# A change to a kernel

A Trainium2 kernel in raw Bass. Each change is traced through the code before it is run; then its result is given, and at the end why.

## The inputs

From the reference program:

~~~python
D_MODEL = 1024
BATCH = 1
SEQ = 1024
DEPTH = 1
GRID_W = 64
CTX_LEN = 256
EPS = 1e-6
HY_WIDTH = D_MODEL // 2
HY_ORDER = 2
SHORT_CONV = 3
FILT_BANDS = 8
FILT_EMB = 1 + 2 * FILT_BANDS
FILT_HIDDEN = 64
DECAY_TARGET = 1e-2
FAST_DECAY_PCT = 0.3
SLOW_DECAY_PCT = 1.5
NA_HEADS = 8
NA_HEAD_DIM = 64
NA_WIDTH = NA_HEADS * NA_HEAD_DIM
NA_WIN_H = 8
NA_WIN_W = 16
NA_COL_BLOCK = 16
NA_COL_BAND = 32
N_EXPERTS = 16
EC_CAPACITY = 2
D_FF_EXPERT = 2816
COL_Q = 3 * HY_WIDTH
COL_K = COL_Q + NA_WIDTH
COL_V = COL_K + NA_WIDTH
COL_G_HY = COL_V + NA_WIDTH
COL_G_NA = COL_G_HY + D_MODEL
P_IN = COL_G_NA + D_MODEL
kernel_name = 'hybrid_hyena_natten_ec_dit_block'
~~~

The reference program's inputs, by name, type and shape:

~~~text
x: float32 [1, 1024, 1024]
c: float32 [1, 1024]
ctx: float32 [1, 256, 1024]
c_ctx: float32 [1024]
w_mod: float32 [1, 1024, 6144]
b_mod: float32 [1, 6144]
norm1_g: float32 [1, 1024]
norm2_g: float32 [1, 1024]
w_in: float32 [1, 1024, 5120]
b_in: float32 [1, 5120]
hy_short_w: float32 [1, 3, 1536]
hy_short_b: float32 [1, 1536]
hy_skip: float32 [1, 2, 512]
filt_w1: float32 [1, 17, 64]
filt_b1: float32 [1, 64]
filt_w2: float32 [1, 64, 64]
filt_b2: float32 [1, 64]
filt_w3: float32 [1, 64, 2048]
filt_freq: float32 [1, 64]
na_rpb: float32 [1, 8, 15, 31]
w_branch_hy: float32 [1, 512, 1024]
w_branch_na: float32 [1, 512, 1024]
w_out: float32 [1, 1024, 1024]
w_router: float32 [1, 1024, 16]
w_gate: float32 [1, 16, 1024, 2816]
w_up: float32 [1, 16, 1024, 2816]
w_down: float32 [1, 16, 2816, 1024]
final_g: float32 [1024]
~~~

## The kernel

This version passes the check below. Parts that the changes do not touch are left out, as marked.

~~~python
import math
from contextlib import ExitStack
import numpy as np
import concourse.bass as bass
from concourse import mybir
F32 = mybir.dt.float32
F32R = mybir.dt.float32r
U32 = mybir.dt.uint32
ALU = mybir.AluOpType
ACT = mybir.ActivationFunctionType
AX_X = mybir.AxisListType.X
P = 128
T = 1024
D = 1024
CTX = 256
W = T + CTX
KD = D // P
TT = T // P
NT = W // P
EPS = 1e-6
HY = 512
HEADS, HD = 8, 64
GRID_W = 64
ROWS = T // GRID_W
WIN_H, WIN_W = 8, 16
E_N, CAP, FF = 16, 128, 2816
# ... lines 27 to 29 left out
NEG = -1.0e30
C_NORM1, C_BIN, C_SW, C_SB, C_SKIP, N_PAR = 0, 8, 48, 84, 96, 104
UNIT = 256
CH_UNIT = UNIT // P
class Tally:
    def __init__(self, eng, sem):
        self.eng, self.sem, self.done, self.turn = eng, sem, 0, 0
    def inc(self, ins):
        ins.then_inc(self.sem, 1)
        self.done += 1
    def wait(self, but=0):
        self.eng.wait_ge(self.sem, self.turn + self.done - but)
    def then_wait(self, ins):
        self.inc(ins)
        self.wait()
    def enter(self, i, per):
        self.start, self.per = self.done, per
        self.turn = i * per
    def leave(self, turns):
        assert self.done - self.start == self.per, (self.done - self.start, self.per)
        self.done, self.turn = self.start + turns * self.per, 0
# ... lines 51 to 53 left out
    def sb(self, name, shape, dt=F32, side="left"):
        return self.ctx.enter_context(self.nc.sbuf_tensor(self.phase + name, shape, dt, side=side))
# ... lines 56 to 59 left out
def inverse_root(dve, dt, act_sqrt, var, root, inv, tmp):
    act_sqrt()
    dt.then_wait(dve.reciprocal(inv, root))
    dt.then_wait(dve.tensor_tensor(tmp, var, inv, ALU.mult))
    dt.then_wait(dve.tensor_tensor(tmp, tmp, inv, ALU.mult))
    dt.then_wait(dve.tensor_scalar(tmp, tmp, -0.5, 1.5, ALU.mult, ALU.add))
    dt.then_wait(dve.tensor_tensor(inv, inv, tmp, ALU.mult))
def modulate_and_norm(nc, sems, a, keep):
    h_hi, h_lo, par, ident = keep["h_hi"], keep["h_lo"], keep["par"], keep["ident"]
    NC = 6 * D // 512
    with ExitStack() as ctx:
# ... lines 71 to 99 left out
        with nc.Block() as block:
            @block.sync
            def _(sp):
                for n, (name, lo, hi) in enumerate((("norm1_g", C_NORM1, C_BIN), ("b_in", C_BIN, C_SW),
                                                    ("hy_short_w", C_SW, C_SB), ("hy_short_b", C_SB, C_SKIP),
                                                    ("hy_skip", C_SKIP, N_PAR))):
                    sp.dma_start(par_rows[lo:hi, :], a[name]).then_inc(rows_in, 16)
                sp.dma_start(ident[:], a["ident"]).then_inc(rows_in, 16)
# ... lines 108 to 116 left out
                sp.dma_start(x_raw[:, 0:TT, :], a["x"].rearrange("(t p) d -> p t d", p=P)).then_inc(x_in, 16)
                sp.dma_start(x_raw[:, TT:NT, :], a["ctx"].rearrange("(t p) d -> p t d", p=P)).then_inc(x_in, 16)
# ... lines 119 to 122 left out
            def _(pe):
                pe.sem_inc(mod_done, 2)
                pe.wait_ge(rows_in, 6 * 16)
                pe.transpose(ps_col[:, 0:N_PAR], par_rows[:], ident[0:N_PAR, 0:N_PAR]).then_inc(par_done, 1)
# ... lines 127 to 142 left out
                for n, (k, g) in enumerate(fills):
                    t0, nt, _ = groups[g]
# ... lines 145 to 151 left out
            def _(act):
# ... lines 153 to 173 left out
            def _(dve):
# ... lines 175 to 179 left out
                with dve.Fori(0, NC // 2) as i:
                    for s in range(2):
                        dve.wait_ge(mod_done, 2 * i + s + 3)
                        dve.tensor_tensor(mod_row[:, 2 * i + s, :], ps_mod[0:2, s, :], mod_row[:, 2 * i + s, :],
                                          ALU.add).then_inc(mod_row_ready, 1)
# ... lines 185 to 188 left out
                for j in range(2):
                    ins = dve.scalar_tensor_tensor(out=scale_col[:, j, :], in0=col[:, 1, j, :], scalar=1.0,
# ... lines 191 to 193 left out
                dve.tensor_scalar(var[:], ss[:], 1.0 / D, EPS, ALU.mult, ALU.add).then_inc(var_ready, 1)
# ... lines 195 to 198 left out
                for n, (k, g) in enumerate(fills):
                    t0, nt, _ = groups[g]
                    cols = slice(t0 * P, (t0 + nt) * P)
                    dve.wait_ge(full_ready, n + 1)
                    dve.tensor_tensor(h_lo[:, k, cols], h_full[:, n % 2, 0:nt * P], h_hi[:, k, cols].bitcast(F32),
                                      ALU.subtract).then_inc(lo_done, 1)
SEG_HY, SEG_Q, SEG_K, SEG_V, SEG_G = (0, 6), (6, 2), (8, 2), (10, 2), (12, 8)
N_UNITS = P_IN // UNIT
def project(nc, sems, a, keep, v_tok):
    h_hi, h_lo, par = keep["h_hi"], keep["h_lo"], keep["par"]
    with ExitStack() as ctx:
# ... lines 210 to 231 left out
        with nc.Block() as block:
            @block.sync
            def _(sp):
                src = a["w_in"].rearrange("(k p) (u n) -> u p k n", p=P, n=UNIT)
                u_d = a["u_d"].rearrange("(c p) t -> c p t", p=P)
                qk_d = a["qk_d"].rearrange("(c p) t -> c p t", p=P)
                g_d = a["g_d"].rearrange("(c p) t -> c p t", p=P)
                def load(u, s):
                    sp.wait_ge(lo_ready, u + 1)
                    sp.dma_start(w_raw[:, s], src[u]).then_inc(w_in[s], 16)
# ... lines 242 to 245 left out
                def store_stage(n, dst, c0, cols):
                    for c in range(CH_UNIT):
                        sp.wait_ge(evacuated, n + (5 if cols == W else 2 * c + 2) + 8)
                        sp.dma_start(dst[c0 + c, :, 0:cols], stage[:, c, 0:cols]).then_inc(stored[c], 16)
# ... lines 250 to 276 left out
            def _(pe):
# ... lines 278 to 280 left out
                def latents(s, n, n8):
                    for c in range(CH_UNIT):
                        banks = [(n8 + 2 * c + th) % 8 for th in range(2)]
                        pe.wait_ge(evacuated, n + 2 * c + 2)
                        for k in range(KD):
                            hi, lo = (w[:, s, k, c * P:(c + 1) * P] for w in (w_hi, w_lo))
# ... lines 287 to 300 left out
                for s in range(2):
# ... lines 302 to 306 left out
                    for c in range(CH_UNIT):
                        for k in range(KD):
                            for x, (w, h) in enumerate(((w_hi, h_hi), (w_hi, h_lo), (w_lo, h_hi))):
                                mm = pe.matmul(ps[:, n % 8, c * CTX:(c + 1) * CTX], w[:, s, k, c * P:(c + 1) * P],
                                               h[:, k, T:W], start=(k == 0 and x == 0), stop=(k == KD - 1 and x == 2))
# ... lines 312 to 314 left out
                for s in range(2):
                    begin(SEG_V[0] + s)
                    for tp in range(NT // 2):
                        n = n_v + 5 * s + tp
                        pe.wait_ge(evacuated, n + 1)
                        for t in range(2):
                            o = ps[:, n % 8, t * UNIT:(t + 1) * UNIT]
                            tok = slice((2 * tp + t) * P, (2 * tp + t + 1) * P)
                            pe.matmul(o, ones[:], bv_row[:, s * UNIT:(s + 1) * UNIT], start=True, stop=False)
                            for k in range(KD):
                                for x, (w, h) in enumerate(((w_hi, h_hi), (w_lo, h_hi), (w_hi, h_lo))):
# ... lines 326 to 333 left out
            def _(act):
                act.sem_inc(evacuated, 8)
                def split(s, i, before):
# ... lines 337 to 339 left out
                    act.activation(w_hi[:, s], w_raw[:, s], ACT.Copy).then_inc(hi_ready, 1)
# ... lines 341 to 343 left out
                def own_bias(c, ch, count):
                    act.activation(bias[:, c:c + 1], par[:, bass.ds(C_BIN + ch, 1)], ACT.Copy).then_inc(bias_ready, 1)
# ... lines 346 to 359 left out
                for s in range(2):
                    n = n_q + 4 * s
                    split(1 - s, (SEG_Q[0] + s + 1) // 2, n)
                    for c in range(CH_UNIT):
                        ch = CH_UNIT * s + c
                        act.wait_ge(stored[c], 16 * (7 + s))
                        for th in range(2):
                            evacuate(n, n % 8, stage[:, c, th * 512:(th + 1) * 512], ACT.Identity,
                                     q_bias[:, ch:ch + 1], HD ** -0.5)
                            n += 1
                for s in range(2):
# ... lines 371 to 379 left out
                    for c in range(CH_UNIT):
                        ins = act.activation(stage[:, c, T:W], ps[:, n % 8, c * CTX:(c + 1) * CTX],
                                             ACT.Identity, bias=biases[c])
                    ins.then_inc(evacuated, 1)
                for s in range(2):
                    split(1 - s, (SEG_V[0] + s + 1) // 2, n_v + 5 * s)
                    for tp in range(NT // 2):
                        n = n_v + 5 * s + tp
                        act.wait_ge(z_done, n + 5)
                        act.activation(v_tok[:, 2 * tp:2 * tp + 2, s * UNIT:(s + 1) * UNIT],
                                       ps[:, n % 8, :].rearrange("p (t c) -> p t c", t=2), ACT.Copy
# ... lines 391 to 407 left out
            def _(dve):
# ... lines 409 to 411 left out
                dt.inc(dve.memset(z_pad[:, :, 0:1], 0.0))
                dt.inc(dve.memset(z_pad[:, :, T + 1:T + 2], 0.0))
                dve.memset(ones[:], 1.0).then_inc(const_ready, 1)
                dve.tensor_scalar(q_bias[:], par[:, C_BIN + 12:C_BIN + 16], HD ** -0.5, None, ALU.mult
                                  ).then_inc(const_ready, 1)
                dt.wait()
                def split(u, s):
                    dve.wait_ge(hi_ready, u + 1)
                    dve.tensor_tensor(w_lo[:, s], w_raw[:, s], w_hi[:, s].bitcast(F32), ALU.subtract
                                      ).then_inc(lo_ready, 1)
                split(0, 0)
                with dve.Fori(0, SEG_HY[1] // 2) as i:
                    dt.enter(i, 8)
                    for s in range(2):
                        split(2 * i + s + 1, 1 - s)
                        for c in range(CH_UNIT):
                            ch = 4 * i + 2 * s + c
                            def w(j):
                                return par[:, bass.ds(C_SW + 12 * j + ch, 1)]
                            dve.wait_ge(evacuated, 2 * ch + 2 + 8)
                            dve.wait_ge(stored[c], 16 * (2 * i + s + 1))
                            dt.then_wait(dve.tensor_scalar(conv[:, c], z_pad[:, c, 1:T + 1], w(1),
                                                           par[:, bass.ds(C_SB + ch, 1)], ALU.mult, ALU.add))
                            dt.then_wait(dve.scalar_tensor_tensor(out=conv[:, c], in0=z_pad[:, c, 0:T], scalar=w(0),
                                                                  in1=conv[:, c], op0=ALU.mult, op1=ALU.add))
                            dve.scalar_tensor_tensor(out=conv[:, c], in0=z_pad[:, c, 2:T + 2], scalar=w(2),
                                                     in1=conv[:, c], op0=ALU.mult, op1=ALU.add
                                                     ).then_inc(conv_ready, 1)
                    dt.leave(SEG_HY[1] // 2)
                for u in range(SEG_Q[0] + 1, SEG_G[0] + 1):
                    split(u, u % 2)
                with dve.Fori(0, SEG_G[1] // 2 - 1) as i:
                    for s in range(2):
                        split(SEG_G[0] + 2 * i + s + 1, 1 - s)
                split(N_UNITS - 1, 1)
def key_rows(i):
    rs = [min(max(r - WIN_H // 2, 0), ROWS - WIN_H) for r in (2 * i, 2 * i + 1)]
    return rs[0], rs[1] + WIN_H - rs[0]
T_ROWS = 14
T_MIN = -6
HALF = P // 2
CTX0 = 5 * P
def attend(nc, sems, a, keep, v_tok, na_t):
# ... lines 455 to 464 stand in the diff
        mask = m.sb("mask", [P, GRID_W])
        score = m.sb("score", [P, 2, (WIN_H + 1) * GRID_W])
        prob = m.sb("prob", [P, 2, CTX0 + CTX])
# ... lines 468 to 488 stand in the diff
            if n % 2:
                out.append((4, r0 // 2 + 4))
            return out
# ... lines 492 to 537 stand in the diff
                        if 2 <= s <= UNITS + 1:
                            n = s - 2
                            pe.wait_ge(copied_a, UNITS * j + n + 2)
# ... lines 541 to 577 stand in the diff
                                           bias=top[:, n % 2, 2:3], accum_out=sums[:, n % 4, 0:1])
                            act.activation(prob[:, n % 2, CTX0:CTX0 + CTX], ps_s[:, n % 2, w:w + CTX], ACT.Exp,
                                           bias=top[:, n % 2, 2:3], accum_out=sums[:, n % 4, 1:2]).then_inc(exps, 1)
# ... lines 581 to 610 stand in the diff
                            bias = edged[:, hh] if rows > WIN_H else table[:, hh, first:first + WIN_H]
                            dve.wait_ge(scored, UNITS * j + n + 2)
                            dt.inc(dve.reduce_max(top[:, n % 2, 1:2], ps_s[:, n % 2, w:w + CTX], AX_X))
                            dt.then_wait(dve.tensor_tensor_reduce(score[:, n % 2, 0:w], ps_s[:, n % 2, 0:w],
                                                                 bias.rearrange("p r c -> p (r c)"), 1.0, -3.0e38,
                                                                 ALU.add, ALU.max, top[:, n % 2, 0:1]))
                            dve.tensor_scalar(top[:, n % 2, 2:3], top[:, n % 2, 0:1], top[:, n % 2, 1:2], -1.0,
                                              ALU.max, ALU.mult).then_inc(max_ready, 1)
                        if 1 <= s <= UNITS:
                            n = s - 1
                            dve.wait_ge(turned, UNITS * j + n + 3)
# ... lines 622 to 641 stand in the diff
NB = T // BLK
TWO_PI_HI = 6.28125
TWO_PI_LO = 2.0 * math.pi - TWO_PI_HI
ROUND = 1.5 * 2.0 ** 23
HALF_C = HY // 2
PASSES = 4
def hyena(nc, sems, a, keep, y_t):
    par, ident = keep["par"], keep["ident"]
    with ExitStack() as ctx:
        m = Maker(nc, ctx, "hyena_")
        feats = m.sb("feats", [FEMB, T])
        w1 = m.sb("w1", [FEMB, FC])
        w2 = m.sb("w2", [FC, FC])
        w3 = m.sb("w3", [P, 4 * HY])
        mlp_col = m.sb("mlp_col", [FC, 5])
        h2 = m.sb("h2", [P, T])
        dft = m.sb("dft", [P, 2, 4, P])
        idft = m.sb("idft", [P, 4, BLK])
        decay = m.sb("decay", [P, 2, 2, HALF_C])
        seg = m.sb("seg", [P, 2, 2, 2, HALF_C])
        win = m.sb("win", [P, 2, 2, NB, 4, HALF_C])
        u_tok = m.sb("u_tok", [P, TT, HALF_C])
        uf = m.sb("uf", [P, 2, NB, 4, HALF_C])
        arg, turns, h1 = (uf[0:FC, 1, x].rearrange("p a b -> p (a b)") for x in range(3))
        yf = m.sb("yf", [P, 2, 4, HALF_C])
        cross = m.sb("cross", [P, 4, HALF_C])
        t1, t2 = m.sb("t1", [P, 4, HALF_C]), m.sb("t2", [P, 4, HALF_C])
        gate = m.sb("gate", [P, 2, 2, BLK])
        ps_a = m.psum("ps_a", [P, 4, 512])
        ps_tap = m.psum("ps_tap", [P, 2, 512])
        ps_out = m.psum("ps_out", [P, 2, 512])
        consts_in, mlp_ps, mlp_arg, mlp_sin, v_in = (
            sems(n) for n in ("hy_consts_in", "mlp_ps", "mlp_arg", "mlp_sin", "v_in"))
        a_done, a_used, tap_done, tap_used, out_done, out_used, y_ready = (
            sems(n) for n in ("a_done", "a_used", "tap_done", "tap_used", "out_done", "out_used", "yf_ready"))
# ... lines 677 to 680 left out
        for q in range(PASSES):
            for i in range(NB):
                a_order += [("seg", q, i, pl) for pl in range(4)] + [("turn", q, i)]
                if i % 2:
                    a_order += [("input", q, i // 2, pl) for pl in range(4)]
        a_at = {what: n for n, what in enumerate(a_order)}
# ... lines 687 to 689 left out
        with nc.Block() as block:
            @block.sync
            def _(sp):
                for dst, name in ((feats[:], "feats"), (w1[:], "filt_w1"), (w2[:], "filt_w2"), (w3[0:FC, :], "filt_w3"),
                                  (mlp_col[:, 0:3], "filt_cols"), (dft[:], "dft"), (idft[:], "idft")):
                    sp.dma_start(dst, a[name]).then_inc(consts_in, 16)
# ... lines 696 to 714 left out
            def _(pe):
# ... lines 716 to 744 left out
                for p in range(-1, PASSES):
                    q = p + 1
                    for i in range(NB):
                        if q < PASSES:
# ... lines 749 to 760 left out
                            to = bank(("turn", q, i))
                            for t in range(2):
                                for c in range(2):
                                    mm = pe.transpose(to[:, (2 * t + c) * P:(2 * t + c + 1) * P],
                                                      y_t[:, 2 * h + c, (2 * i + t) * P:(2 * i + t + 1) * P], ident[:])
                            mm.then_inc(a_done, 1)
                            if i % 2:
                                pe.wait_ge(a_used, a_at["turn", q, i] + 1)
# ... lines 769 to 786 left out
            def _(act):
# ... lines 788 to 790 left out
                for n, what in enumerate(a_order):
                    kind, q, i = what[0:3]
                    h, src = q % 2, ps_a[:, n % 4, :].rearrange("p (x c) -> p x c", x=2)
# ... lines 794 to 802 left out
                    act.activation(out, src, ACT.Copy).then_inc(a_used, 1)
            @block.vector
            def _(dve):
# ... lines 806 to 809 left out
                for layer in range(2):
                    dt.then_wait(dve.tensor_tensor(mlp_col[:, 3 + layer:4 + layer], mlp_col[:, 0:1],
                                                   mlp_col[:, 1 + layer:2 + layer], ALU.mult))
                for layer in range(2):
# ... lines 814 to 817 left out
                    dt.wait()
                    dt.then_wait(dve.tensor_scalar(turns, arg, 1.0 / (2.0 * math.pi), ROUND, ALU.mult, ALU.add))
                    dt.then_wait(dve.tensor_scalar(turns, turns, -ROUND, None, ALU.add))
                    dt.then_wait(dve.scalar_tensor_tensor(out=arg, in0=turns, scalar=-TWO_PI_HI, in1=arg,
                                                          op0=ALU.mult, op1=ALU.add))
                    dt.then_wait(dve.scalar_tensor_tensor(out=arg, in0=turns, scalar=-TWO_PI_LO, in1=arg,
# ... lines 824 to 826 left out
                def decayed(q, i):
# ... lines 828 to 831 left out
                    for s in range(2):
                        dve.wait_ge(tap_done, 2 * (NB * q + i) + s + 1)
                        ins = dve.tensor_tensor(
                            seg[:, i % 2, s], ps_tap[:, s, :].rearrange("p (d c) -> p d c", d=2),
                            decay[:, i % 2, s, :].unsqueeze(1).broadcast_to([P, 2, HALF_C]), ALU.mult)
                        if i == 0 and s == 0:
                            dt.then_wait(ins)
                            ins = dve.memset(seg[0:1, 0, 0, 1, :], 0.0)
                        ins.then_inc(tap_used, 1)
                def products(p, i):
# ... lines 842 to 845 left out
                    for j in range(NB):
# ... lines 847 to 852 left out
                        else:
                            dt.wait(1)
                            dt.inc(dve.tensor_tensor(t1[:].rearrange(planes, e=2), re, u, ALU.mult))
                            dt.wait(1)
                            dt.inc(dve.tensor_tensor(t2[:].rearrange(planes, e=2), im, u, ALU.mult))
                            dt.wait(1)
                            dt.inc(dve.tensor_tensor(y, y, t1[:], ALU.add))
                            dt.wait(1)
                            dt.inc(dve.tensor_tensor(cross[:], cross[:], t2[:], ALU.add if i >= j else ALU.subtract))
                    dt.wait()
# ... lines 863 to 865 left out
                    dt.wait()
                    dve.sem_inc(y_ready, 1)
                def gated(p, i):
# ... lines 869 to 876 left out
                    dt.wait()
                    pair = y_t[:, 2 * h:2 * h + 2, i * BLK:(i + 1) * BLK]
                    dve.tensor_tensor(pair, pair, gate[:, i % 2], ALU.mult).then_inc(out_used, 1)
                for p in range(-1, PASSES):
# ... lines 881 to 888 left out
                    if q < PASSES:
                        h = q % 2
                        dve.wait_ge(a_used, PER_A * (q + 1))
                        for b in range(NB - 1, 0, -1):
# ... lines 893 to 896 left out
                            dt.wait()
# ... lines 898 to 900 left out
                        dt.wait()
                    if p >= 0:
                        gated(p, NB - 1)
def merge(nc, sems, a, y_t, na_t, m_t):
    with ExitStack() as ctx:
# ... lines 906 to 910 left out
        part = m.sb("part", [P, 2, 2, 512])
# ... lines 912 to 916 left out
        with nc.Block() as block:
            @block.sync
            def _(sp):
# ... lines 920 to 931 left out
            def _(pe):
                pe.sem_inc(branched, 4)
                pe.wait_ge(in_lo_ready, 8)
                with pe.Fori(0, KD // 2) as i:
                    for s in range(2):
                        pe.wait_ge(bl_ready, 2 * i + s + 3)
                        for th in range(2):
                            n = 2 * s + th
                            pe.wait_ge(merged, 4 * i + n + 1)
                            for b in range(2):
                                for k in range(4):
                                    hi, lo = b_hi[:, s, b, k, :], b_lo[:, s, b, k, :]
# ... lines 944 to 949 left out
            def _(act):
                def split(s, i, d):
                    act.wait_ge(w_in[s], 32 * i + 32)
                    act.wait_ge(branched, 2 * d + 2)
                    act.activation(b_hi[:, s], b_raw[:, s], ACT.Copy).then_inc(bh_ready, 1)
                for b, src in enumerate((y_t, na_t)):
                    for k in range(4):
                        act.activation(in_hi[:, b, k, :], src[:, k, :], ACT.Copy).then_inc(in_hi_ready, 1)
# ... lines 958 to 961 left out
            def _(dve):
# ... lines 963 to 965 left out
                for b, src in enumerate((y_t, na_t)):
                    for k in range(4):
                        dve.wait_ge(in_hi_ready, 4 * b + k + 1)
                        dve.tensor_tensor(in_lo[:, b, k, :], src[:, k, :], in_hi[:, b, k, :].bitcast(F32),
                                          ALU.subtract).then_inc(in_lo_ready, 1)
# ... lines 971 to 974 left out
                def gated(i, s):
                    for th in range(2):
# ... lines 977 to 983 left out
                        dt.wait()
# ... lines 985 to 996 left out
def project_out(nc, sems, a, keep, m_t, logits):
    ident = keep["ident"]
    with ExitStack() as ctx:
# ... lines 1000 to 1011 left out
        ps_o = m.psum("ps_o", [P, 2, D])
# ... lines 1013 to 1017 left out
        wo_hi, wo_lo, m_split, projected, x1_ready, squared, var_ready, rooted, normed, turned, copied, routed = (
# ... lines 1019 to 1021 left out
        with nc.Block() as block:
            @block.sync
            def _(sp):
                w = a["w_out"].rearrange("(k p) n -> k p n", p=P)
                mod = a["mod_d"]
                for k in range(KD):
                    sp.wait_ge(wo_lo, k + 1)
                    sp.dma_start(w_raw[:, k % 2], w[k]).then_inc(wo_in[k % 2], 16)
                    if k == 1:
                        for dst, at in ((g1_row, 2 * D), (shift_row, 3 * D), (scale_row, 4 * D)):
                            sp.dma_start(dst[:], bass.AP(mod.tensor, at, [[0, P], [1, D]])).then_inc(rows_in, 16)
# ... lines 1033 to 1054 left out
                for s in range(2):
                    sp.wait_ge(stored[s], 32 * (TT // 2 + 1))
            @block.tensor
            def _(pe):
                pe.sem_inc(projected, 2)
                pe.sem_inc(turned, 2)
# ... lines 1061 to 1072 left out
                def route(t, s):
# ... lines 1074 to 1077 left out
                    mm.then_inc(turned, 1)
# ... lines 1079 to 1094 left out
            def _(act):
                act.sem_inc(copied, 1)
                for k in range(KD):
                    act.wait_ge(wo_in[k % 2], 16 * (k // 2 + 1))
                    act.activation(w_hi[:, k, :], w_raw[:, k % 2, :], ACT.Copy).then_inc(wo_hi, 1)
                act.wait_ge(x1_ready, 2)
                with act.Fori(0, TT // 2) as i:
                    for s in range(2):
# ... lines 1103 to 1108 left out
                        act.wait_ge(turned, t + 3)
                        act.wait_ge(routed, t + 1)
                        act.activation(h2_t[:].rearrange("p k q -> p (k q)"), ps_h[:], ACT.Copy).then_inc(copied, 1)
            @block.vector
            def _(dve):
# ... lines 1114 to 1120 left out
                dt.then_wait(dve.scalar_tensor_tensor(out=scale_row[:], in0=scale_row[:], scalar=1.0, in1=gain_row[:],
# ... lines 1122 to 1125 left out
                def split(t, s):
                    src = m_t[:, :, bass.ds(t * P, P)] if not isinstance(t, int) else m_t[:, :, t * P:(t + 1) * P]
                    dve.wait_ge(projected, t + 1)
                    dt.then_wait(dve.tensor_scalar(m_hi[:, s], src, 1.0, None, ALU.mult))
                    dve.tensor_tensor(m_lo[:, s], src, m_hi[:, s].bitcast(F32), ALU.subtract).then_inc(m_split, 1)
                def residual(t, s, i):
                    dve.wait_ge(projected, t + 3)
                    dve.wait_ge(stored[s], 32 * i + 32)
                    dt.then_wait(dve.tensor_tensor(x1[:, s], ps_o[:, s], g1_row[:], ALU.mult))
                    dve.wait_ge(xt_in[s], 16 * i + 16)
                    dve.tensor_tensor(x1[:, s], x1[:, s], x_in[:, s], ALU.add).then_inc(x1_ready, 1)
                    dve.wait_ge(squared, t + 1)
                    st = [stat[:, s, x:x + 1] for x in range(5)]
                    dve.tensor_scalar(st[1], st[0], 1.0 / D, EPS, ALU.mult, ALU.add).then_inc(var_ready, 1)
                    inverse_root(dve, dt, lambda: dve.wait_ge(rooted, t + 1), st[1], st[2], st[3], st[4])
                    dve.wait_ge(turned, t + 1)
                    dt.then_wait(dve.scalar_tensor_tensor(out=h2[:, s], in0=x1[:, s], scalar=st[3], in1=scale_row[:],
                                                          op0=ALU.mult, op1=ALU.mult))
                    dve.tensor_tensor(h2[:, s], h2[:, s], shift_row[:], ALU.add).then_inc(normed, 1)
# ... lines 1145 to 1155 left out
UNITS = []
# ... lines 1157 to 1164 left out
PARTS = 3
assert N_U % RAW == 0 and N_U % PARTS == 0
LAST_OF = {(name, c): u for u, (name, c, q, parts) in enumerate(UNITS) if q == parts - 1}
def unit_source(a, e, u):
# ... lines 1169 to 1173 left out
    rows = KD // parts
    return a["w_" + name].rearrange("e (k p) n -> e p k n", p=P)[e][:, rows * q:rows * (q + 1), at:at + w]
def unit_view(slot, u):
    name, c, _, parts = UNITS[u]
    return slot.rearrange("p (r n) -> p r n", r=2 if name == "down" else KD // parts)
def choose(nc, sems, a, keep, logits, raw, raw_in, gate_col, idx_col):
    ident = keep["ident"]
    with ExitStack() as ctx:
# ... lines 1182 to 1185 left out
        rows = m.sb("rows", [E_N, T])
# ... lines 1187 to 1193 left out
        with nc.Block() as block:
            @block.sync
            def _(sp):
# ... lines 1197 to 1199 left out
            def _(act):
# ... lines 1201 to 1203 left out
            def _(pe):
# ... lines 1205 to 1210 left out
                pe.transpose(ps_c[:, 1, 0:E_N], where_f[:], ident[0:E_N, 0:E_N]).then_inc(best_turned, 1)
            @block.vector
            def _(dve):
# ... lines 1214 to 1216 left out
                dt.then_wait(dve.reduce_max(top[:], lg, AX_X))
                dve.tensor_tensor(aff[:], lg, wide(top), ALU.subtract).then_inc(shifted, 1)
                dve.wait_ge(exped, 1)
                dt.then_wait(dve.reduce_sum(total[:], aff[:], AX_X))
                dt.then_wait(dve.reciprocal(inv[:], total[:]))
                dve.tensor_tensor(aff[:], aff[:], wide(inv), ALU.mult).then_inc(aff_ready, 1)
                dve.wait_ge(aff_turned, 1)
                dt.then_wait(dve.tensor_copy(rows[:], ps_r[0:E_N, :]))
                for r in range(CAP // 8):
                    eight = slice(8 * r, 8 * r + 8)
                    dt.then_wait(dve.max(best[:, eight], rows[:]))
# ... lines 1228 to 1230 left out
                    dt.wait()
# ... lines 1232 to 1235 left out
def experts(nc, sems, a, keep, raw, raw_in, gate_col, idx_col):
    ident = keep["ident"]
    with ExitStack() as ctx:
# ... lines 1239 to 1252 left out
        hi_ready, lo_ready, used, silu_done, multiplied, turned_h, h_high, h_parts = (
# ... lines 1254 to 1257 left out
        N_C = len(CHUNKS)
# ... lines 1259 to 1273 left out
        with nc.Block() as block:
            @block.sync
            def _(sp):
                sp.dma_start(g2_row[:], bass.AP(a["mod_d"].tensor, 5 * D, [[0, P], [1, D]])).then_inc(g2_in, 16)
# ... lines 1278 to 1288 left out
            def _(pool):
# ... lines 1290 to 1297 left out
                for e in range(E_N):
                    gather(e + 1)
                    pool.wait_ge(y_ready, e + 2)
                    pool.indirect_dma_start(acc, bass.IndirectOffsetOnAxis(ap=idx_col[:, e:e + 1], axis=0), y[:], None,
                                            compute_op=ALU.add).then_inc(scattered, 16)
# ... lines 1303 to 1305 left out
            def _(pe):
                pe.sem_inc(used, 3)
# ... lines 1308 to 1320 left out
                def unit(e, u):
                    name, c, q, parts = UNITS[u]
                    w = CHUNKS[c][1]
                    hi, lo = (unit_view(x[:, u % PARTS], u) for x in (w_hi, w_lo))
                    pe.wait_ge(lo_ready, N_U * e + u + 1 + RAW)
                    if name == "down":
# ... lines 1327 to 1330 left out
                        for r in range(2):
                            f = 2 * q + r
                            ht = [x[:, c % 2, f, :] for x in (ht_hi, ht_lo)]
                            first, last = c == 0 and f == 0, c == N_C - 1 and f == w // P - 1
# ... lines 1335 to 1338 left out
                    else:
# ... lines 1340 to 1342 left out
                        rows = KD // parts
# ... lines 1344 to 1348 left out
                    mm.then_inc(used, 1)
# ... lines 1350 to 1366 left out
            def _(act):
                act.sem_inc(silu_done, 2)
                def high_x(count):
                    half = count[1]
                    act.wait_ge(turned_x, count[0] + 1)
                    act.activation(xt_hi[:, 4 * half:4 * half + 4, :], ps_x[:].rearrange("p (k q) -> p k q", q=P),
                                   ACT.Copy).then_inc(x_high, 1)
# ... lines 1374 to 1394 left out
            def _(dve):
# ... lines 1396 to 1433 left out
def last_norm(nc, sems, a, out):
    with ExitStack() as ctx:
# ... lines 1436 to 1444 left out
        with nc.Block() as block:
            @block.sync
            def _(sp):
                src, dst = a["acc_d"].rearrange("(t p) d -> t p d", p=P), out[0].rearrange("(t p) d -> t p d", p=P)
# ... lines 1449 to 1456 left out
            def _(act):
# ... lines 1458 to 1465 left out
            def _(dve):
# ... lines 1467 to 1475 left out
def program(nc, a, out):
    with ExitStack() as ctx:
        m = Maker(nc, ctx)
        sems = m.sem
# ... lines 1480 to 1482 left out
        keep = {"ident": m.sb("identity", [P, P]), "par": m.sb("par", [P, N_PAR])}
        with ExitStack() as mixer:
            with ExitStack() as values:
                with ExitStack() as projection:
# ... lines 1487 to 1490 left out
                    v_tok = Maker(nc, values).sb("v_tok", [P, NT, 512], side="right")
# ... lines 1492 to 1512 left out
def laid_out(inputs):
# ... lines 1514 to 1521 left out
    rpb = np.pad(x["na_rpb"][0], ((0, 0), (0, 0), (48, P - 48 - (2 * WIN_W - 1))))
# ... lines 1523 to 1537 left out
    turn = np.arange(BLK)[:, None, None] * (f[None] + 0.5) * (2.0 * math.pi / (2 * BLK))
# ... lines 1539 to 1555 left out
~~~

## The check

Each version is built for the chip and then run in the instruction-level simulator with its race detector on. The run must end, and the outputs must be finite and agree with the reference within bounds. A version can fail by a data race, a semaphore race, a deadlock, NaN or inf, wrong values, a read of memory that it has not written, or a refusal by the build. The simulator fills memory that was never written with NaN and refuses most reads of bytes that still belong to an earlier tile. The race detector takes semaphore waits and drains, with what follows from them, as order. Queue order serves between TensorE's matmuls and transposes, except in the row-tile case below; on another engine it does not order a compute instruction's write after an earlier compute instruction's read, whatever the distance. It also counts as data races, when nothing orders them, two engines on one PSUM bank and 32-partition quadrant, reads included; two matmuls from different row tiles of one tiling mode into one bank and quadrant; and two Pool instructions in which different Q7 cores both read or both write the same 16 partitions, the cores being counted from each operand's start partition. A wait on an engine's compute instruction covers its earlier compute instructions. Most reads of SBUF or PSUM bytes last written under another tensor's name are refused, padding included.

## Change 1, to the kernel above

~~~diff
--- before.py
+++ after.py
@@ -455,10 +455,10 @@
     ident = keep["ident"]
     with ExitStack() as ctx:
         m = Maker(nc, ctx, "attn_")
-        q_raw = m.sb("q_raw", [P, T])
-        k_raw = m.sb("k_raw", [P, W])
-        q_hi, q_lo = m.sb("q_hi", [P, T], F32R), m.sb("q_lo", [P, T], F32R)
-        k_hi, k_lo = m.sb("k_hi", [P, W], F32R), m.sb("k_lo", [P, W], F32R)
+        q_raw = m.sb("q_raw", [P, 2, T])
+        k_raw = m.sb("k_raw", [P, 2, W])
+        q_two = m.sb("q_two", [P, 2, T], F32R)
+        k_hi, k_lo = m.sb("k_hi", [P, 2, W], F32R), m.sb("k_lo", [P, 2, W], F32R)
         t_raw = m.sb("t_raw", [P, 2, T_ROWS, GRID_W])
         table = m.sb("table", [P, 2, T_ROWS, GRID_W])
         edged = m.sb("edged", [P, 2, WIN_H + 1, GRID_W])
@@ -468,21 +468,21 @@
         prob_t = m.sb("prob_t", [P, 2, 7, P])
         top = m.sb("top", [P, 2, 3])
         sums = m.sb("sums", [P, 4, 4])
-        na = m.sb("na", [P, 2, P])
+        na = m.sb("na", [P, TT, P])
         ps_s = m.psum("ps_s", [P, 2, 1024])
         ps_t = m.psum("ps_t", [P, 2, 512])
         ps_o = m.psum("ps_o", [P, 2, 512])
         qk_in, t_in, mask_in = (sems(n) for n in ("qk_in", "t_in", "mask_in"))
-        qk_hi, qk_lo, tables, scored, max_ready, exps, turned = (
-            sems(n) for n in ("qk_hi", "qk_lo", "tables", "scored", "max_ready", "exps", "turned"))
+        q_high, k_high, q_split, k_split, tables, scored, max_ready, exps, turned = (
+            sems(n) for n in ("q_high", "k_high", "q_split", "k_split", "tables", "scored", "max_ready", "exps", "turned"))
         copied_a, copied_b, filled, used, step, zeros = (
             sems(n) for n in ("copied_a", "copied_b", "filled", "used", "c_dve_step", "zeros"))
         PAIRS, UNITS, STEPS = HEADS // 2, 2 * TT, 2 * TT + 4
         FILLS = UNITS + TT
         def f_unit(n):
-            return n + max(n - 1, 0) // 2
+            return n + max(n - TT - 2, 0)
         def f_turn(i):
-            return min(3 * i + 3, FILLS - 1)
+            return min(UNITS, i + TT + 3) + i
         def blocks(i):
             r0, n = key_rows(i)
             out = [(b, r0 // 2 + b) for b in range(n // 2)]
@@ -492,46 +492,55 @@
         with nc.Block() as block:
             @block.sync
             def _(sp):
-                qk = a["qk_d"].rearrange("(w j p) t -> w j p t", w=2, p=P)
+                qk = a["qk_d"].rearrange("(w g p) t -> w g p t", w=2, p=HD)
                 sp.dma_start(mask[:], a["na_mask"]).then_inc(mask_in, 16)
-                for j in range(PAIRS):
-                    sp.wait_ge(qk_lo, j + 1)
-                    sp.dma_start(q_raw[:], qk[0, j][:, 0:T]).then_inc(qk_in, 16)
-                    sp.dma_start(k_raw[:], qk[1, j]).then_inc(qk_in, 16)
-                    sp.wait_ge(tables, j + 1)
-                    rpb = a["rpb"]
-                    for hh in range(2):
-                        for half in range(2):
-                            src = bass.AP(rpb.tensor, ((2 * j + hh) * 15 + 1 - half) * P + 1,
-                                          [[1, GRID_W], [P, T_ROWS], [1, GRID_W]])
-                            sp.dma_start(t_raw[half * HALF:(half + 1) * HALF, hh], src).then_inc(t_in, 16)
+                rpb = a["rpb"]
+                for g in range(HEADS):
+                    hh = g % 2
+                    if g >= 2:
+                        sp.wait_ge(k_split, g - 1)
+                        sp.wait_ge(q_split, g - 1)
+                    for half in range(2):
+                        rows = slice(half * HALF, (half + 1) * HALF)
+                        sp.dma_start(q_raw[rows, hh], qk[0, g][:, 0:T]).then_inc(qk_in, 16)
+                        sp.dma_start(k_raw[rows, hh], qk[1, g]).then_inc(qk_in, 16)
+                    if g >= 2:
+                        sp.wait_ge(tables, g - 1)
+                    for half in range(2):
+                        src = bass.AP(rpb.tensor, (g * 15 + 1 - half) * P + 1, [[1, GRID_W], [P, T_ROWS], [1, GRID_W]])
+                        sp.dma_start(t_raw[half * HALF:(half + 1) * HALF, hh], src).then_inc(t_in, 16)
+                sp.wait_ge(qk_in, 64 * HEADS)
+                sp.wait_ge(t_in, 32 * HEADS)
+                sp.sem_inc(qk_in, 64)
+                sp.sem_inc(t_in, 32)
             @block.tensor
             def _(pe):
                 pe.sem_inc(scored, 1)
                 pe.sem_inc(turned, 2)
                 pe.sem_inc(filled, 2)
                 with pe.Fori(0, PAIRS) as j:
-                    pe.wait_ge(qk_lo, j + 2)
                     for s in range(STEPS):
                         if s < UNITS:
-                            i, hh = s // 2, s % 2
+                            i, hh = s % TT, s // TT
                             r0, rows = key_rows(i)
-                            part = slice(hh * HALF, (hh + 1) * HALF)
+                            if i == 0:
+                                pe.wait_ge(k_split, 2 * j + hh + 1)
+                                pe.wait_ge(q_split, 2 * j + hh + 1)
                             cols = [(0, r0 * GRID_W, 512), (512, T, CTX)]
                             if rows > WIN_H:
                                 cols = [(0, r0 * GRID_W, 512), (512, r0 * GRID_W + 512, GRID_W), (576, T, CTX)]
                             pe.wait_ge(exps, UNITS * j + s + 1)
                             for o, c, w in cols:
-                                for x, (q, k) in enumerate(((q_hi, k_hi), (q_hi, k_lo), (q_lo, k_hi))):
-                                    mm = pe.matmul(ps_s[:, s % 2, o:o + w], q[part, i * P:(i + 1) * P],
-                                                   k[part, c:c + w], start=(x == 0), stop=(x == 2))
+                                for x, k in enumerate((k_hi, k_lo)):
+                                    mm = pe.matmul(ps_s[:, s % 2, o:o + w], q_two[:, hh, i * P:(i + 1) * P],
+                                                   k[:, hh, c:c + w], start=(x == 0), stop=(x == 1))
                             mm.then_inc(scored, 1)
                         if 1 <= s <= UNITS:
                             n = s - 1
                             pe.wait_ge(exps, UNITS * j + n + 3)
                             pe.wait_ge(copied_a, UNITS * j + n + 1)
                             pe.wait_ge(copied_b, UNITS * j + n + 1)
-                            for b, _ in blocks(n // 2) + [(5, 0), (6, 0)]:
+                            for b, _ in blocks(n % TT) + [(5, 0), (6, 0)]:
                                 mm = pe.transpose(ps_t[:, b // 4, (b % 4) * P:(b % 4 + 1) * P],
                                                   prob[:, n % 2, b * P:(b + 1) * P], ident[:])
                             mm.then_inc(turned, 1)
@@ -541,37 +550,46 @@
                             pe.wait_ge(copied_b, UNITS * j + n + 2)
                             f = f_unit(n)
                             pe.wait_ge(used, FILLS * j + f + 1)
-                            todo = blocks(n // 2) + [(5, TT), (6, TT + 1)]
+                            todo = blocks(n % TT) + [(5, TT), (6, TT + 1)]
                             for x, (b, tile) in enumerate(todo):
                                 mm = pe.matmul(ps_o[:, f % 2, 0:HD], prob_t[:, n % 2, b, :],
-                                               v_tok[:, tile, bass.ds(j * P + (n % 2) * HD, HD)],
+                                               v_tok[:, tile, bass.ds(j * P + n // TT * HD, HD)],
                                                start=(x == 0), stop=(x == len(todo) - 1))
                             mm.then_inc(filled, 1)
-                        if s >= 4 and s % 2 == 0:
-                            i = s // 2 - 2
+                        if s >= TT + 4:
+                            i = s - TT - 4
                             f = f_turn(i)
-                            pe.wait_ge(used, FILLS * j + max(f_unit(2 * i + 1) + 3, f + 1))
-                            pe.transpose(ps_o[:, f % 2, 0:P], na[:, i % 2, :], ident[:]).then_inc(filled, 1)
+                            pe.wait_ge(used, FILLS * j + max(f_unit(TT + i) + 3, f + 1))
+                            pe.transpose(ps_o[:, f % 2, 0:P], na[:, i, :], ident[:]).then_inc(filled, 1)
             @block.scalar
             def _(act):
                 act.sem_inc(exps, 2)
                 act.sem_inc(copied_b, 1)
                 act.wait_ge(zeros, 1)
+                def high(hh, which):
+                    dst, src, done = ((q_two, q_raw, q_high), (k_hi, k_raw, k_high))[which]
+                    act.activation(dst[:, hh], src[:, hh], ACT.Copy).then_inc(done, 1)
+                act.wait_ge(qk_in, 64)
+                high(0, 0)
+                high(0, 1)
                 with act.Fori(0, PAIRS) as j:
-                    act.wait_ge(qk_in, 32 * j + 32)
-                    act.wait_ge(scored, UNITS * j + 1)
-                    act.activation(q_hi[:], q_raw[:], ACT.Copy)
-                    act.activation(k_hi[:], k_raw[:], ACT.Copy).then_inc(qk_hi, 1)
                     for s in range(UNITS + 1):
+                        if s in (1, TT + 1):
+                            nh = s // TT
+                            act.wait_ge(qk_in, 64 * (2 * j + nh) + 128)
+                            act.wait_ge(scored, UNITS * j + TT * nh + 1)
+                            high(1 - nh, 0)
+                        if s in (3, TT + 3):
+                            high(1 - s // TT, 1)
                         if s >= 1:
                             n = s - 1
-                            lo = 4 if key_rows(n // 2)[1] > WIN_H else 5
+                            lo = 4 if key_rows(n % TT)[1] > WIN_H else 5
                             act.wait_ge(turned, UNITS * j + n + 3)
                             act.wait_ge(filled, FILLS * j + (f_unit(n - 2) + 3 if n >= 2 else 2))
                             act.activation(prob_t[:, n % 2, lo:7, :], ps_t[:, 1, (lo - 4) * P:3 * P].rearrange(
                                 "p (b q) -> p b q", q=P), ACT.Copy).then_inc(copied_b, 1)
                         if s < UNITS:
-                            n, w = s, key_rows(s // 2)[1] * GRID_W
+                            n, w = s, key_rows(s % TT)[1] * GRID_W
                             act.wait_ge(max_ready, UNITS * j + n + 1)
                             act.wait_ge(turned, UNITS * j + n + 1)
                             act.activation(prob[:, n % 2, 0:w], score[:, n % 2, 0:w], ACT.Exp,
@@ -581,30 +599,37 @@
             @block.vector
             def _(dve):
                 dt = Tally(dve, step)
-                dve.sem_inc(qk_lo, 1)
-                dve.sem_inc(tables, 1)
                 dve.sem_inc(copied_a, 1)
                 dve.sem_inc(used, 2)
                 dve.memset(prob[:, :, 9 * GRID_W:CTX0], 0.0).then_inc(zeros, 1)
+                dve.memset(edged[0:HALF, :, WIN_H], NEG)
+                dve.memset(edged[HALF:P, :, 0], NEG)
                 dve.wait_ge(mask_in, 16)
+                def low_q(g, hh):
+                    dve.wait_ge(q_high, g + 1)
+                    dve.tensor_tensor(q_two[HALF:P, hh], q_raw[HALF:P, hh], q_two[HALF:P, hh].bitcast(F32),
+                                      ALU.subtract).then_inc(q_split, 1)
+                def low_k(g, hh):
+                    dve.wait_ge(k_high, g + 1)
+                    dve.tensor_tensor(k_lo[:, hh], k_raw[:, hh], k_hi[:, hh].bitcast(F32), ALU.subtract
+                                      ).then_inc(k_split, 1)
+                def make_table(g, hh):
+                    dve.wait_ge(t_in, 32 * g + 32)
+                    dt.then_wait(dve.tensor_tensor(table[:, hh], t_raw[:, hh, :, ::-1], mask[:].unsqueeze(1).broadcast_to(
+                        [P, T_ROWS, GRID_W]), ALU.add))
+                    for part, first in ((slice(0, HALF), 0), (slice(HALF, P), 1)):
+                        src = table[part, hh, first - WIN_H // 2 - T_MIN:first + WIN_H // 2 - T_MIN]
+                        dt.inc(dve.tensor_scalar(edged[part, hh, first:first + WIN_H], src, 1.0, None, ALU.mult))
+                    dt.wait()
+                    dve.sem_inc(tables, 1)
+                low_q(0, 0)
+                low_k(0, 0)
+                make_table(0, 0)
                 with dve.Fori(0, PAIRS) as j:
-                    dt.enter(j, 4 + 4 * UNITS)
-                    dve.wait_ge(qk_hi, j + 1)
-                    dve.tensor_tensor(q_lo[:], q_raw[:], q_hi[:].bitcast(F32), ALU.subtract)
-                    dve.tensor_tensor(k_lo[:], k_raw[:], k_hi[:].bitcast(F32), ALU.subtract).then_inc(qk_lo, 1)
-                    dve.wait_ge(t_in, 64 * j + 64)
-                    for hh in range(2):
-                        dt.inc(dve.tensor_tensor(table[:, hh], t_raw[:, hh, :, ::-1], mask[:].unsqueeze(1).broadcast_to(
-                            [P, T_ROWS, GRID_W]), ALU.add))
-                    dt.wait()
-                    dve.tensor_copy(edged[:], table[:, :, -WIN_H // 2 - T_MIN:WIN_H // 2 + 1 - T_MIN]).then_inc(tables, 1)
-                    dve.wait_ge(tables, j + 2)
-                    dt.inc(dve.memset(edged[0:HALF, :, WIN_H], NEG))
-                    dt.inc(dve.memset(edged[HALF:P, :, 0], NEG))
-                    dt.wait()
+                    dt.enter(j, 6 + 4 * UNITS)
                     for s in range(STEPS + 1):
                         if s < UNITS:
-                            n, i, hh = s, s // 2, s % 2
+                            n, i, hh = s, s % TT, s // TT
                             r0, rows = key_rows(i)
                             w = rows * GRID_W
                             first = r0 - 2 * i - T_MIN
@@ -622,20 +647,23 @@
                             dve.wait_ge(filled, FILLS * j + (f_unit(n - 2) + 3 if n >= 2 else 2))
                             dve.tensor_copy(prob_t[:, n % 2, 0:4, :], ps_t[:, 0, :].rearrange(
                                 "p (b q) -> p b q", q=P)).then_inc(copied_a, 1)
-                        if s >= 5 and s % 2 == 1:
-                            i = (s - 5) // 2
+                        if s % TT in (2, 4, 5) and s < UNITS:
+                            make = {2: low_q, 4: low_k, 5: make_table}[s % TT]
+                            make(2 * j + s // TT + 1, 1 - s // TT)
+                        if s >= TT + 5:
+                            i = s - TT - 5
                             f = f_turn(i)
                             dve.wait_ge(filled, FILLS * j + f + 3)
                             dve.tensor_scalar(na_t[:, j, i * P:(i + 1) * P], ps_o[:, f % 2, 0:P], 1.0, None,
                                               ALU.mult).then_inc(used, 1)
                         if 2 <= s <= UNITS + 1:
-                            n, i = s - 2, (s - 2) // 2
+                            n, i = s - 2, (s - 2) % TT
                             f = f_unit(n)
                             dt.then_wait(dve.tensor_tensor(sums[:, n % 4, 2:3], sums[:, n % 4, 0:1],
                                                            sums[:, n % 4, 1:2], ALU.add))
                             dt.then_wait(dve.reciprocal(sums[:, n % 4, 3:4], sums[:, n % 4, 2:3]))
                             dve.wait_ge(filled, FILLS * j + f + 3)
-                            dve.tensor_scalar(na[:, i % 2, (n % 2) * HD:(n % 2 + 1) * HD], ps_o[:, f % 2, 0:HD],
+                            dve.tensor_scalar(na[:, i, n // TT * HD:(n // TT + 1) * HD], ps_o[:, f % 2, 0:HD],
                                               sums[:, n % 4, 3:4], None, ALU.mult).then_inc(used, 1)
                     dt.leave(PAIRS)
 BLK = 256
~~~

### Trace

1. Hunks in order.
- Buffers: `q_raw`, `k_raw`, `k_hi`, `k_lo` gain a head slot of two. `q_two` replaces `q_hi`/`q_lo`. `na` gets TT slots.
- Semaphores: `qk_hi`/`qk_lo` become `q_high`, `k_high`, `q_split`, `k_split`. `f_unit` and `f_turn` are renumbered.
- SP: loads go per head g into slot g % 2, four DMAs on `qk_in` and two on `t_in` per head, plus a final `sem_inc` on each.
- PE: unit s becomes (i = s % 8, hh = s // 8), with two matmuls per column group and turns from s = 12.
- ACT: `high` runs before the loop and at s = 1, 3, 9, 11.
- DVE: `low_q`, `low_k`, `make_table` run before the loop and at s = 2, 4, 5, 10, 12, 13. The edge memsets move to the front.

2. Buffers. The Q/K set grows from 27 KiB to 8 + 10 + 8 + 20 = 46 KiB, and `na` from 1 to 4 KiB. The printed attend buffers then come to about 87 KiB per partition. `hyena` prints `win` alone at 64 KiB beside many others, so this growth gives no ground for a space failure, although the full total cannot be formed.

3. Does the merged product hold? Both partition halves of `q_raw` load the same head, and so do both halves of `k_raw`. ACT copies all 128 partitions of q into `q_two`, and `low_q` overwrites partitions 64 to 127 with `q_raw - q_two`. One K = 128 matmul with `k_hi` gives hi·khi + lo·khi. The second with `k_lo` adds hi·klo + lo·klo. This is the old sum plus a tiny term. `low_q` starts both SBUF inputs at partition 64, so there is no quadrant mismatch.

4. Fill numbers. `f_unit` gives 0..10 for n = 0..10, then 12, 14, 16, 18, 20. `f_turn` gives 11, 13, 15, 17, 19, 21, 22, 23. Together they cover 0..23 once. PE at s = 12 issues f10 then f11, at s = 17 f20 then f21, and at s = 19 f23. DVE consumes f11 then f12 at s = 13, f19 then f20 at s = 17, and f23 at s = 20, the last trip of `range(STEPS + 1)`. The orders agree.

5. Can those waits deadlock? Turn 1 at PE s = 13 (f13) needs `used` >= 14 with the two initial counts, so f0..f11 consumed. DVE consumes f11 at its s = 13, and the `scored` and `turned` it needs first are issued earlier in PE's s = 13. Turn 7 needs max(20 + 3, 24) = 24, so f0..f21, which DVE finishes at s = 18. No cycle there. Turn i also needs unit 8 + i evacuated, which `f_unit(TT + i) + 3` covers, so `na` is complete when read.

6. Split overwrites. At j = 0, s = 1, ACT waits `scored >= 1` (the seed) and writes slot 1. At s = 9 it waits 9, so units 0..7 are done before slot 0 is overwritten. At j = 1, s = 1 it waits 17, so units 8..15 are done before slot 1. DVE's `k_lo` write follows `k_high`, which ACT raises after that wait. PE waits both splits at i = 0. These overwrites close.

7. Table and edges. The `edged` memsets have no increment, but `dt.then_wait` in `make_table` waits on a later DVE instruction and covers them. Rows 2:10 for the top half and 3:11 for the bottom equal the old 2:11 with one blanked row each. `make_table` makes 1 + 2 increments twice per pair, so 6 + 4·16 satisfies `dt.enter`. `tables` rises after `dt.wait()`, before SP reloads `t_raw`.

8. Last-trip counts. At j = 3, s = 9 ACT waits `64 * 7 + 128` = 576. Eight heads give 512, and `sp.sem_inc(qk_in, 64)` after `sp.wait_ge(qk_in, 64 * HEADS)` supplies the rest. `t_in` needs 288 = 256 + 32. The dummy ninth head reuses already loaded bytes. No hang.

9. Are the partial waits on `qk_in` sound at the start? Head 0 issues four DMAs, each with `.then_inc(qk_in, 16)`, and two on `t_in`. The gate `if g >= 2` skips head 1, so SP issues its four `qk_in` DMAs at once, with no wait on head 0. Eight DMAs worth 128 are in flight on one semaphore. ACT meanwhile stands at `act.wait_ge(qk_in, 64)`, then reads `q_raw[:, 0]` and `k_raw[:, 0]`.

10. Could queue order rescue that? The Trainium skill's DMA page says completion is not FIFO per issuing engine, and that two DMAs in flight sharing one semaphore let a later one's engine increments fill an earlier one's count, so each in-flight slot needs its own semaphore. For instance early engine increments of head 1's DMAs can fill the count to 64 while head 0's last K half is still landing. The wait of 64 can be met by different increments, and `high(0, 1)` can then read `k_raw` unordered with its load.

11. Does it recur? Head 2 is gated by `k_split`, `q_split` >= 1, meaning head 0 is split. Head 1 may still be in flight, while ACT's s = 1 wait of 128 aims at heads 0 and 1, so head 2's increments can stand in. `t_in` is the same: `make_table(0, 0)` waits 32 while head 1's two table DMAs may already be in flight. No line between heads 0 and 1 makes SP wait `t_in` or `qk_in`. The old code could not do this: its next Q/K load waited `qk_lo`, which followed the full `qk_in` count.

12. Weighing. Fill order, overwrites, tables and final counts close. The shared `qk_in` count is exposed on the first ACT wait in the phase, with `t_in` behind it. The unordered read of `q_raw`/`k_raw` is its consequence. The forecast is a semaphore race on `qk_in`, with a data race on the raw slots as the next most likely report.

Verdict before the run: it fails with a semaphore race (chance of passing: 7 in 100).

### Result

The version failed with a semaphore race.

~~~text
SemaphoreRace: Activation (I-3465) waits for semaphore $134 qk_in >= 64, which can be met by SP (I-2743) (incremented it to 16), SP (I-2744) (incremented it to 32), SP (I-2745) (incremented it to 48), SP (I-2746) (incremented it to 64) and also by SP (I-2749) (incremented it to 80), SP (I-2750) (incremented it to 96), SP (I-2751) (incremented it to 112), SP (I-2752) (incremented it to 128): on hardware the wait may pass after either.
~~~

## Trying a fix

Step 9 found it: the wait `qk_in >= 64` is meant for head 0's four DMAs, I-2743 to I-2746, while I-2749 to I-2752 are head 1's, issued ungated by `if g >= 2`. Step 11 gives the same slip on `t_in` and at later heads.

~~~diff
--- before.py
+++ after.py
@@ -498,4 +498,7 @@
                 for g in range(HEADS):
                     hh = g % 2
+                    if g:
+                        sp.wait_ge(qk_in, 64 * g)
+                        sp.wait_ge(t_in, 32 * g)
                     if g >= 2:
                         sp.wait_ge(k_split, g - 1)
~~~

Head g is now issued only after the full counts `64 * g` and `32 * g`, so its increments follow those that every earlier wait counted. ACT's and DVE's thresholds stay whole heads, and both slots stay in use. SP waits only for DMAs already issued, so no cycle appears, and no buffer or semaphore is added. The remaining risk is a second fault hidden by the first, such as one in the mixed DMA and `sem_inc` counts. Chance of passing: 85 in 100.

The patched version passed the check.

The pass bears out the forecast that the added waits close the race and that no cycle appears. It does not show that the `t_in` wait is needed, because no run tested it alone; the patched version was not run on a chip. The patch cures the fault but adds more order than needed: SP no longer has two heads' loads in flight, and the next head's Q/K loads also wait for the table loads before them. Both head slots stay.

## Why change 1 failed

The rule: a wait for at least a count of DMA increments still in flight is safe from an increment that it did not count only where that increment is ordered after the wait, or after the increments that the wait did count. The Trainium skill's DMA page gives one way to keep it: one semaphore per in-flight slot. The old loop also shared one count, but `sp.wait_ge(qk_lo, j + 1)` held the next pair's loads until the previous pair was counted and split. A chip would be exposed too: the page reports stale reads on trn2 from this pattern. This kernel on a chip: not run.

The trace in hindsight. The forecast was right, and steps 9 and 10 decided it. Step 12 calls the exposed wait the first ACT wait in the phase; it is the first ACT wait on `qk_in`, and `act.wait_ge(zeros, 1)` stands before it. Recounted and correct: 576 = 512 + 64 and 288 = 256 + 32 in step 8, the fill numbers 0 to 23 in step 4, and 46 KiB in step 2.

The second fault of step 11, `t_in` at 32 with head 1's table loads in flight, was not reported in the failing run. The patched version does not have it: SP waits `t_in` at `32 * g` before it issues head g.

To carry over. When a change turns one gated load into two slots that are loaded ahead, check for each partial wait on a DMA semaphore whether the next slot's DMAs can already be raising it. Either each slot in flight has its own semaphore, with its reload gated on that slot's full count, or, on a shared semaphore, loads that a wait does not count are issued only after that wait or after the increments that it counts.
